# Hyena convolution and attention mixer with expert-choice mixture of experts

A Trainium2 kernel in Tile, and a series of changes to it. Each change is traced through the code, then its result is given.

The kernel projects 256 tokens through `w_in`, runs eight Hyena channel blocks (`hy_proj`, `filters`, `hy_mix`) and eight attention heads (`qkv_proj`, `qkv_post`, `attend`), then mixes both halves with `out_proj` and feeds a router and 16 experts. Operands of the input and output projections are split into high and low `float32r` parts, by `split`, `xload`, `hy_mix` and `attend`, and their products are summed in PSUM. The Python generators in `side` are advanced by `tick()` once per projection unit and in draining loops, so the order in which instructions are written interleaves post-processing with matmuls. Weights stream through ring pools whose tiles share the tag `w`; PSUM is divided into four `m` banks and two each of `ip0` and `ip1`. Tile derives the semaphores from reads and writes and hands out the slots of each tag in the order of first writes.

## The inputs

The reference program's inputs, by name, type and shape:

~~~text
x: float32 [1, 256, 2048]
w_in: float32 [2048, 4608]
b_in: float32 [4608]
hy_conv_w: float32 [3, 3072]
hy_conv_b: float32 [3072]
hy_ffn_w1: float32 [33, 64]
hy_ffn_b1: float32 [64]
hy_sin_f1: float32 [64]
hy_ffn_w2: float32 [64, 64]
hy_ffn_b2: float32 [64]
hy_sin_f2: float32 [64]
hy_ffn_w3: float32 [64, 4096]
hy_decay: float32 [2, 2, 1024]
hy_skip: float32 [2, 1024]
q_norm: float32 [128]
k_norm: float32 [128]
g_hy: float32 [1024]
g_attn: float32 [1024]
w_out: float32 [2048, 2048]
ln1_g: float32 [2048]
ln1_b: float32 [2048]
w_router: float32 [2048, 16]
b_router: float32 [16]
w_gate: float32 [16, 2048, 1536]
w_up: float32 [16, 2048, 1536]
w_down: float32 [16, 1536, 2048]
ln2_g: float32 [2048]
ln2_b: float32 [2048]
~~~

## The kernel

This version passes the check below.

~~~python
import itertools
import math
from contextlib import ExitStack
import numpy as np
import concourse.bass as bass
import concourse.tile as tile
from concourse import mybir
F32 = mybir.dt.float32
FR = mybir.dt.float32r
AF = mybir.ActivationFunctionType
ALU = mybir.AluOpType
AX = mybir.AxisListType
D = 2048
L = 256
KD = D // 128
HW = 1024
NCT = HW // 128
NH = 8
E = 16
FF = 1536
CAP = 32
EPS = 1e-6
ALPHA = 2.0 ** 0.25
SLOT = 3072
OUT_CHUNKS = [(0, 384), (384, 384), (768, 384), (1152, 384), (1536, 256), (1792, 256)]
EG = 2
MAGIC = 12582912.0
KL = OUT_CHUNKS[-1][0] // 128
RA = 3
RB = 4
RD = 4
RC_ = 2
NSPLIT = 4
AHEAD = 2
XCI = 3
XH = 0
PRE = (0, 1, 2)
AHD = (0,)
FSTEP = 3
F0 = 0
F1 = 1
F2 = 1
EXTRA = 4
Y2 = 2
HOT1 = 4
HOT2 = 14
WARM = 3
PI2 = [6.28125, 0.0019350051879882812, 3.0199159819e-07]
def constants():
    i = np.arange(128)
    tau = i + 0.5
    k = np.stack([i, 255 - i])
    th = 2.0 * math.pi * (k + 0.5) / 512.0
    ang = tau[:, None, None] * th[None]
    cf, sf = np.cos(ang), np.sin(ang)
    l = 2 * i[:, None] + np.arange(2)[None]
    al = l[:, :, None] * th[0][None, None]
    fc, fs = np.cos(al), np.sin(al)
    ic = np.cos(ang).transpose(2, 1, 0) / 256.0
    si = np.sin(ang).transpose(2, 1, 0) / 256.0
    f4 = np.float32
    inv = f4(1.0) / (f4(10000.0) ** (np.arange(0, 64, 2, dtype=f4) / f4(64)))
    tok = np.arange(L)
    rang = np.concatenate([(tok // 64).astype(f4)[:, None] * inv, (tok % 64).astype(f4)[:, None] * inv], 1)
    rc, rs = np.cos(rang), np.sin(rang)
    rc2 = np.concatenate([rc, rc], 1).reshape(2, 128, 128).transpose(1, 0, 2)
    rs2 = np.concatenate([-rs, rs], 1).reshape(2, 128, 128).transpose(1, 0, 2)
    t = np.linspace(0.0, 1.0, L, dtype=f4)
    nt = -t[l]
    mix = [cf, sf, fc, fs, ic, si, nt, rc2, rs2]
    mix = np.concatenate([m.reshape(128, -1).astype(f4) for m in mix], 1)
    w = f4(2.0 * math.pi) * np.arange(L, dtype=f4)[:, None] / f4(L)
    f = np.linspace(1e-4, 15, 16, dtype=f4)[None]
    emb = np.concatenate([t[:, None], np.cos(f * w), -np.sin(f * w)], 1).astype(f4)
    embt = emb[l.T.reshape(-1)].T
    sel = np.zeros((128, 16), f4)
    for g in range(4):
        sel[32 * g + np.arange(16), np.arange(16)] = 1.0
    base = np.concatenate([np.eye(128, dtype=f4), sel, np.tile(np.arange(1, 33, dtype=f4), (128, 1)),
                           np.ones((128, 1), f4), np.full((128, 1), ALPHA, f4)], 1)
    return np.ascontiguousarray(mix), np.ascontiguousarray(embt), np.ascontiguousarray(base)
def layout(i):
    c = np.ascontiguousarray
    n = {k: np.asarray(v) for k, v in i.items()}
    x = n["x"].reshape(L, D)
    o = {}
    o["mixc"], embt, o["base"] = constants()
    o["xt"] = c(x.T.reshape(KD, 128, L).transpose(1, 0, 2))
    o["xr"] = c(x.reshape(2, 128, D).transpose(1, 0, 2))
    dei = np.concatenate([np.arange(0, 128, 2), np.arange(1, 128, 2)])
    cols = []
    qo, ko, vo = 3 * HW, 3 * HW + 1024, 3 * HW + 1280
    cols += [ko + dei, ko + 128 + dei, vo + np.arange(128), vo + 128 + np.arange(128)]
    cols += [qo + h * 128 + dei for h in range(NH)]
    qkv = np.concatenate(cols)
    hy = np.concatenate([j * HW + ct * 128 + np.arange(128) for ct in range(NCT) for j in range(3)])
    perm = np.concatenate([hy, qkv])
    w = n["w_in"][:, perm].reshape(2, 8, 128, 12, 384)
    o["win"] = c(w.transpose(3, 0, 2, 1, 4).reshape(12, 2, 128, SLOT))
    o["bqkv"] = c(n["b_in"][qkv].reshape(1, 1536))
    hp = np.zeros((128, NCT, 18), np.float32)
    for j in range(3):
        s = slice(j * HW, (j + 1) * HW)
        hp[:, :, 5 * j] = n["b_in"][s].reshape(NCT, 128).T
        for m in range(3):
            hp[:, :, 5 * j + 1 + m] = n["hy_conv_w"][m, s].reshape(NCT, 128).T
        hp[:, :, 5 * j + 4] = n["hy_conv_b"][s].reshape(NCT, 128).T
    for m in range(2):
        hp[:, :, 15 + m] = n["hy_skip"][m].reshape(NCT, 128).T
    hp[:, :, 17] = n["g_hy"].reshape(NCT, 128).T
    ln = lambda v: v.reshape(KD, 128).T
    wr = n["w_router"].reshape(KD, 128, E).transpose(1, 0, 2)
    o["par"] = c(np.concatenate([ln(n["ln1_g"]), ln(n["ln1_b"]), wr.reshape(128, -1),
                                 np.broadcast_to(n["b_router"], (128, E)), n["g_attn"].reshape(NH, 128).T,
                                 hp.reshape(128, -1)], 1))
    nrm = []
    for g in (n["q_norm"], n["k_norm"]):
        nrm += [g[0::2], g[1::2], g[1::2], g[0::2]]
    o["nrm"] = c(np.concatenate(nrm).reshape(1, 512))
    ffn = np.concatenate([n["hy_ffn_w2"], n["hy_ffn_b1"][:, None], n["hy_sin_f1"][:, None],
                          n["hy_ffn_b2"][:, None], n["hy_sin_f2"][:, None]], 1)
    o["ffn"] = c(np.concatenate([ffn, ffn], 0))
    o["emb"] = c(np.concatenate([embt, n["hy_ffn_w1"]], 1))
    w3 = n["hy_ffn_w3"].reshape(64, 4, NCT, 128).transpose(2, 0, 1, 3).reshape(NCT, 64, 512)
    o["w3"] = c(np.concatenate([w3, w3], 1))
    o["dec"] = c(n["hy_decay"].reshape(4, NCT, 128).transpose(1, 0, 2).reshape(NCT, 1, 512))
    wo = n["w_out"].reshape(2, 8, 128, D)
    o["wo"] = c(np.concatenate([wo[:, :, :, a:a + b].transpose(0, 2, 1, 3).reshape(2, 128, 8 * b)
                                for a, b in OUT_CHUNKS], 2))
    for k in ("w_gate", "w_up"):
        o[k] = c(n[k].reshape(E, 8, 2, 128, FF).transpose(0, 1, 3, 2, 4).reshape(E, 8, 128, SLOT))
    o["w_down"] = c(n["w_down"].reshape(E, 12, 128, 8, 256).transpose(0, 3, 2, 1, 4).reshape(E, 8, 128, SLOT))
    o["rows"] = c(np.stack([n["ln1_g"], n["ln1_b"], n["ln2_g"], n["ln2_b"]]).reshape(1, 4 * D))
    return o
ORDER = ["mixc", "base", "xt", "xr", "win", "bqkv", "par", "nrm", "ffn", "emb", "w3", "dec", "wo",
         "w_gate", "w_up", "w_down", "rows"]
def body(tc, a, out, upto=None):
    nc = tc.nc
    V, S, G, T, Q = nc.vector, nc.scalar, nc.gpsimd, nc.tensor, nc.sync
    main = ExitStack()
    def bcast(ap, n, off=0):
        return bass.AP(tensor=ap.tensor, offset=ap.offset + off, ap=[[0, 128], [1, n]])
    per = main.enter_context(tc.tile_pool(name="per", bufs=1, side="left"))
    ring_a = main.enter_context(tc.tile_pool(name="ra", bufs=RA, side="left"))
    s1b = ExitStack()
    pb = s1b.enter_context(tc.tile_pool(name="pb", bufs=1, side="left"))
    s1a = ExitStack()
    pa = s1a.enter_context(tc.tile_pool(name="pa", bufs=1, side="left"))
    s1h = ExitStack()
    wk = s1h.enter_context(tc.tile_pool(name="wk", bufs=2, side="right"))
    psum = main.enter_context(tc.tile_pool(name="psum", bufs=2, space=bass.MemoryType.PSUM))
    rings = [ring_a]
    state = {"n": 0}
    def slot(dt=F32):
        p = rings[state["n"] % len(rings)]
        state["n"] += 1
        return p.tile([128, SLOT], dt, name="w", tag="w")
    def bank(shape, tag="m"):
        return psum.tile(shape, F32, name=tag, tag=tag, bufs=4 if tag == "m" else 2)
    def big(dt=F32):
        return per.tile([128, 4096], dt, name="big", tag="big", bufs=2)
    base = per.tile([128, 178], F32, name="base")
    par = per.tile([128, 456], F32, name="par")
    ident = base[:, 0:128]
    sel = base[:, 128:144]
    iota = base[:, 144:176]
    ones = base[:, 176:177]
    alpha = base[:, 177:178]
    g1, b1 = par[:, 0:16], par[:, 16:32]
    wr = par[:, 32:288].rearrange("p (k e) -> p k e", e=E)
    br = par[:, 288:304]
    g_att = par[:, 304:312]
    hp = par[:, 312:456].rearrange("p (c n) -> p c n", n=18)
    mh = per.tile([128, 8], F32, name="mh")
    V.memset(mh, -0.5)
    nb = per.tile([128, 2, 2], F32, name="nb")
    G.memset(nb, 1.0)
    def rsqrt(o, v, shape):
        G.tensor_tensor(o, v, mh[:, 0:1].to_broadcast(shape) if len(shape) == 2 else
                        mh[:, None, 0:1].to_broadcast(shape), op=ALU.pow)
    warm = wk.tile([128, 512], F32, name="warm", tag="dc", bufs=1)
    G.memset(warm, 0.0)
    pw = bank([128, 512])
    for _ in range(WARM):
        T.matmul(pw, warm[:, :128], warm, start=True, stop=True)
    emb = wk.tile([33, 320], F32, name="emb", tag="w3", bufs=2)
    ffn = wk.tile([128, 68], F32, name="ffn", bufs=1)
    pre = wk.tile([128, 8], F32, name="pre", tag="y", bufs=1)
    V.memset(pre, 0.0)
    S.activation(pre, pre, AF.Sin)
    xh = big(FR).rearrange("p (k t) -> p k t", t=L)
    xl = big(FR).rearrange("p (k t) -> p k t", t=L)
    wt = {}
    def load_win(i):
        wt[i] = []
        for h in range(2):
            t = slot()
            Q.dma_start(t, a["win"][i, h])
            wt[i].append(t)
    def xload(k, n, tag, bufs):
        s = wk.tile([128, 256 * n], F32, name="xs", tag=tag, bufs=bufs)
        Q.dma_start(s, a["xt"][:, k:k + n, :].rearrange("p k t -> p (k t)"))
        dh = xh[:, k:k + n, :].rearrange("p k t -> p (k t)")
        S.activation(dh, s, AF.Copy)
        V.tensor_tensor(xl[:, k:k + n, :].rearrange("p k t -> p (k t)"), s, dh.bitcast(F32), op=ALU.subtract)
    def split(src, n):
        h = pb.tile([128, 768], FR, name="sh", bufs=NSPLIT)
        l = pb.tile([128, 768], FR, name="sl", bufs=NSPLIT)
        S.activation(h[:, :n], src, AF.Copy)
        V.tensor_tensor(l[:, :n], src, h[:, :n].bitcast(F32), op=ALU.subtract)
        return h, l
    w0 = [slot()]
    def wpart(h, q, n):
        Q.dma_start(w0[h][:, q * 768:(q + n) * 768], a["win"][0, h, :, q * 768:(q + n) * 768])
    xload(0, 2, "t1", 1)
    wpart(0, 0, 1)
    xload(2, 2, "t2", 1)
    wpart(0, 1, 1)
    Q.dma_start(emb, a["emb"])
    Q.dma_start(ffn, a["ffn"])
    xload(4, 4, "gt", 2)
    wpart(0, 2, 2)
    xload(8, 4, "gt", 2)
    w0.append(slot())
    wpart(1, 0, 2)
    xload(12, 4, "pm", 1)
    wpart(1, 2, 2)
    wt[0] = w0
    Q.dma_start(par, a["par"])
    w1 = [slot(), slot()]
    Q.dma_start(w1[0], a["win"][1, 0])
    Q.dma_start(base, a["base"])
    mixc = wk.tile([128, 1538], F32, name="mixc", bufs=1)
    Q.dma_start(mixc, a["mixc"][:, 0:1538])
    wt[1] = w1
    tab = lambda n: mixc[:, n * 256:(n + 1) * 256].rearrange("p (a b) -> p a b", a=2)
    CF, SF, FC, FS, IC, IS = [tab(n) for n in range(6)]
    NT = mixc[:, 1536:1538]
    h2 = wk.tile([128, 2, 128], FR, name="h2", bufs=1)
    def sine(dst, ps, b, f, n):
        t = wk.tile([128, n], F32, name="sa", tag="hw", bufs=2)
        r = wk.tile([128, n], F32, name="sb", tag="hw", bufs=2)
        for i, p in enumerate(ps):
            V.tensor_scalar(t[:, i * 128:(i + 1) * 128], p, b, f, op0=ALU.add, op1=ALU.mult)
        V.tensor_scalar(r, t, 1.0 / (2.0 * math.pi), MAGIC, op0=ALU.mult, op1=ALU.add)
        V.tensor_scalar(r, r, -MAGIC, None, op0=ALU.add)
        for cst in PI2:
            V.scalar_tensor_tensor(t, r, -cst, t, op0=ALU.mult, op1=ALU.add)
        V.tensor_scalar(t, t, 3.1415925, -3.1415925, op0=ALU.min, op1=ALU.max)
        S.activation(dst, t, AF.Sin)
    def filter_mlp():
        p1 = bank([128, 128])
        for z in range(2):
            T.matmul(p1[64 * z:64 * z + 64, :], emb[:, 256:320], emb[:, 128 * z:128 * z + 128], start=True, stop=True)
        h1 = wk.tile([128, 128], F32, name="h1", tag="dc", bufs=1)
        sine(h1, [p1], ffn[:, 64:65], ffn[:, 65:66], 128)
        yield
        yield
        yield
        p2 = [bank([128, 128]) for _ in range(2)]
        for z in range(2):
            zs = slice(64 * z, 64 * z + 64)
            for q in range(2):
                T.matmul(p2[z][64 * q:64 * q + 64, :], ffn[zs, 0:64], h1[zs, :], start=True, stop=True)
        hf = wk.tile([128, 256], F32, name="hf", tag="sqy", bufs=1)
        sine(hf, p2, ffn[:, 66:67], ffn[:, 67:68], 256)
        hr = h2.rearrange("p z l -> p (z l)")
        S.activation(hr, hf, AF.Copy)
        V.tensor_tensor(hr[64:128], hf[64:128], hr[64:128].bitcast(F32), op=ALU.subtract)
        yield
        yield
    tabs = pa.tile([128, 2, 2, 2, 128], F32, name="tabs")
    def rope_tables():
        rcs = wk.tile([128, 2, 2, 128], F32, name="rcs", tag="t2", bufs=1)
        Q.dma_start(rcs.rearrange("p z a b -> p (z a b)"), a["mixc"][:, 1538:2050])
        nrm = wk.tile([128, 512], F32, name="nrm", tag="w3", bufs=2)
        Q.dma_start(nrm, bcast(a["nrm"], 512))
        for m in range(2):
            for z, tb_ in enumerate((rcs[:, 0], rcs[:, 1])):
                gsl = nrm[:, (2 * m + z) * 128:(2 * m + z + 1) * 128]
                G.tensor_tensor(tabs[:, m, z], tb_, gsl[:, None, :].to_broadcast([128, 2, 128]), op=ALU.mult)
    mxh = [p.tile([128, KD // 2, L], FR, name="mxh") for p in (pa, pb)]
    mxl = [p.tile([128, KD // 2, L], FR, name="mxl") for p in (pa, pb)]
    sqa = pa.tile([128, L], F32, name="sqa")
    sqh = pa.tile([128, L], F32, name="sqh")
    rr = per.tile([128, 2, 2], F32, name="rr")
    kT = pa.tile([128, 2, L], F32, name="kT")
    vt = pa.tile([128, 2, 2, 128], F32, name="vt")
    rsq = pa.tile([128, 2, NH], F32, name="rsq")
    nrsq = pa.tile([128, 2, NH], F32, name="nrsq")
    qts = {}
    def units(srcs, n, per_unit, mm):
        todo = [(t, u) for t in srcs for u in range(per_unit)]
        parts = {}
        def prep(i):
            if i < len(todo):
                t, u = todo[i]
                parts[i] = split(t[:, u * n:(u + 1) * n], n)
        for i in range(AHEAD):
            prep(i)
        for i in range(len(todo)):
            prep(i + AHEAD)
            mm(i, *parts.pop(i))
            yield
    def qkv_proj(i, box):
        ts = wt.pop(NCT + i)
        ps = [bank([128, 512], f"ip{t}") for t in range(2)]
        box.extend(ps)
        def mm(kp, h, l):
            for kk in range(2):
                k = 2 * kp + kk
                c = slice(kk * 384, (kk + 1) * 384)
                for t in range(2):
                    ts_ = slice(t * 128, (t + 1) * 128)
                    o = ps[t][:, :384]
                    T.matmul(o, xh[:, k, ts_], h[:, c], start=k == 0, stop=False)
                    T.matmul(o, xl[:, k, ts_], h[:, c], start=False, stop=False)
                    T.matmul(o, xh[:, k, ts_], l[:, c], start=False, stop=k == KD - 1)
        yield from units(ts, 768, 4, mm)
    def qkv_post(i, ps):
        bq = pa.tile([128, 384], F32, name="bq", bufs=1)
        Q.dma_start(bq, bcast(a["bqkv"], 384, i * 384))
        raw = pa.tile([128, 2, 3, 128], F32, name="raw", bufs=1)
        for t in range(2):
            if i < 2:
                vs = slice(256, 384) if i == 0 else slice(0, 128)
                V.tensor_tensor(vt[:, t, i, :], ps[t][:, vs], bq[:, vs], op=ALU.add)
            qs = slice(0, 256) if i == 0 else slice(128, 384) if i == 1 else slice(0, 384)
            n = (qs.stop - qs.start) // 128
            V.tensor_tensor(raw[:, t, :n].rearrange("p h d -> p (h d)"), ps[t][:, qs], bq[:, qs], op=ALU.add)
        ss = pa.tile([128, 2, 3], F32, name="ss", bufs=2)
        for t in range(2):
            for j in range(n):
                jk = pa.tile([128, 128], F32, name="jk", bufs=1)
                S.activation(jk, raw[:, t, j], AF.Square, accum_out=ss[:, t, j:j + 1])
        r = pa.tile([128, 2, 3], F32, name="r", bufs=2)
        V.tensor_scalar(ss[:, :, :n], ss[:, :, :n], 1.0 / 128.0, EPS, op0=ALU.mult, op1=ALU.add)
        rsqrt(r[:, :, :n], ss[:, :, :n], [128, 2, n])
        m = 1 if i == 0 else 0
        heads = [0, 1] if i == 0 else [0, 1] if i == 1 else [2, 3, 4] if i == 2 else [5, 6, 7]
        if m == 0:
            hs = slice(heads[0], heads[0] + n)
            V.tensor_scalar(rsq[:, :, hs], r[:, :, :n], 128.0 ** -0.5, None, op0=ALU.mult)
            V.tensor_scalar(nrsq[:, :, hs], r[:, :, :n], -(128.0 ** -0.5), None, op0=ALU.mult)
        rot = [None, None]
        for t in range(2):
            ta = pa.tile([128, 3, 128], F32, name="ta", bufs=2)
            tb = pa.tile([128, 3, 128], F32, name="tb", bufs=1)
            rot[t] = ta
            G.tensor_tensor(ta[:, :n], raw[:, t, :n], tabs[:, m, 0, t, None, :].to_broadcast([128, n, 128]),
                            op=ALU.mult)
            for z in range(2):
                V.tensor_tensor(tb[:, :n, z * 64:(z + 1) * 64], raw[:, t, :n, (1 - z) * 64:(2 - z) * 64],
                                tabs[:, m, 1, t, None, z * 64:(z + 1) * 64].to_broadcast([128, n, 64]),
                                op=ALU.mult)
            V.tensor_tensor(ta[:, :n], ta[:, :n], tb[:, :n], op=ALU.add)
            if m == 1:
                for j in range(2):
                    V.tensor_scalar(ta[:, j], ta[:, j], r[:, t, j:j + 1], None, op0=ALU.mult)
        for _ in range(Y2):
            yield
        gens = []
        for j in range(n):
            pt = bank([128, L])
            for t in range(2):
                T.transpose(pt[:, t * 128:(t + 1) * 128], rot[t][:, j, :], ident)
            if m == 1:
                dst = kT[:, j, :]
            else:
                dst = pa.tile([128, L], F32, name="qT", bufs=3)
                qts[heads[j]] = dst
                gens.append(attend(heads[j]))
            S.activation(dst, pt, AF.Copy)
        yield
        live = []
        while gens or live:
            if gens:
                live.append(gens.pop(0))
            for g in list(live):
                if next(g, None) is None:
                    live.remove(g)
            yield
    def attend(h):
        kv = h // 4
        qT = qts.pop(h)
        ps = bank([128, 2, L])
        for t in range(2):
            T.matmul(ps[:, t, :], qT[:, t * 128:(t + 1) * 128], kT[:, kv, :], start=True, stop=True)
        st = pa.tile([128, 2, 4], F32, name="st", bufs=2)
        V.tensor_reduce(st[:, :, 0], ps, axis=AX.X, op=ALU.max)
        V.tensor_tensor(st[:, :, 1], st[:, :, 0], nrsq[:, :, h], op=ALU.mult)
        p = pa.tile([128, 2, L], F32, name="p", bufs=2)
        for t in range(2):
            S.activation(p[:, t, :], ps[:, t, :], AF.Exp, bias=st[:, t, 1:2], scale=rsq[:, t, h:h + 1],
                         accum_out=st[:, t, 2:3])
        V.reciprocal(st[:, :, 3], st[:, :, 2])
        for t in range(2):
            V.tensor_scalar(p[:, t, :], p[:, t, :], st[:, t, 3:4], None, op0=ALU.mult)
        yield True
        pt = bank([128, 2, L])
        for kb in range(2):
            for t in range(2):
                T.transpose(pt[:, kb, t * 128:(t + 1) * 128], p[:, t, kb * 128:(kb + 1) * 128], ident)
        pT = pa.tile([128, 2, L], F32, name="pT", bufs=1)
        S.activation(pT, pt, AF.Copy)
        yield True
        po = bank([128, L])
        for kb in range(2):
            T.matmul(po, vt[:, kb, kv, :], pT[:, kb, :], start=kb == 0, stop=kb == 1)
        S.activation(mxh[1][:, h, :], po, AF.Copy, scale=g_att[:, h:h + 1])
        V.scalar_tensor_tensor(mxl[1][:, h, :], po, g_att[:, h:h + 1], mxh[1][:, h, :].bitcast(F32),
                               op0=ALU.mult, op1=ALU.subtract)
        if h == 0:
            S.activation(sqa, po, AF.Square)
        else:
            sq = pa.tile([128, L], F32, name="sq", bufs=1)
            S.activation(sq, po, AF.Square)
            G.tensor_tensor(sqa, sqa, sq, op=ALU.add)
    def filters(ct):
        for _ in range(F0 if ct else 0):
            yield
        gt = wk.tile([128, 2, 2, 2, 128], F32, name="gt", bufs=2)
        gts[ct] = gt
        w3 = wk.tile([128, 512], F32, name="w3", bufs=2)
        Q.dma_start(w3, a["w3"][ct])
        dc = wk.tile([128, 512], F32, name="dc", bufs=1)
        Q.dma_start(dc, bcast(a["dec"], 512, ct * 512))
        S.activation(dc, dc, AF.Abs)
        wh = wk.tile([128, 512], FR, name="wh", tag="hw", bufs=2)
        wl = wk.tile([128, 512], FR, name="wl", tag="hw", bufs=2)
        for _ in range(F1 if ct else 0):
            yield
        S.activation(wh, w3, AF.Copy)
        G.tensor_tensor(wl, w3, wh.bitcast(F32), op=ALU.subtract)
        for _ in range(F2 if ct else 1):
            yield
        pm = wk.tile([128, 2, 2, L], F32, name="pm", bufs=1)
        ph = [bank([128, 512]) for _ in range(2)]
        for z in range(2):
            T.matmul(ph[z], h2[:, z, :], wh, start=True, stop=False)
            T.matmul(ph[z], h2[:, z, :], wl, start=False, stop=True)
        for z in range(2):
            hw = wk.tile([128, 512], F32, name="hw", bufs=2)
            S.activation(hw, dc, AF.Exp, scale=NT[:, z:z + 1])
            V.tensor_tensor(hw, hw, ph[z], op=ALU.mult)
            if z == 0:
                G.memset(hw[0:1, 256:512], 0.0)
            G.tensor_tensor(pm[:, 0, z], hw[:, 0:256], hw[:, 256:512], op=ALU.add)
            G.tensor_tensor(pm[:, 1, z], hw[:, 0:256], hw[:, 256:512], op=ALU.subtract)
        for z, tb_ in enumerate((FC, FS)):
            for _ in range(FSTEP if z == 0 and ct else 1):
                yield
            pe = bank([128, 2, L])
            for p_ in range(2):
                T.matmul(pe[:, p_, :], tb_[:, p_, :], pm[:, z, p_, :], start=True, stop=True)
            ev = wk.tile([128, 2, 128], F32, name="ev", bufs=1)
            S.activation(ev.rearrange("p a b -> p (a b)"), pe[:, 0, :], AF.Copy)
            od = pe[:, 1, :].rearrange("p (a b) -> p a b", a=2)
            V.tensor_tensor(gt[:, :, z, 0, :], od, ev, op=ALU.add)
            if z == 0:
                V.tensor_tensor(gt[:, :, z, 1, :], ev, od, op=ALU.subtract)
            else:
                V.tensor_tensor(gt[:, :, z, 1, :], od, ev, op=ALU.subtract)
        done.add(ct)
    def conv(u, cti, o, dcol, y):
        cs = wk.tile([128, 2, 128], F32, name="cs", bufs=2)
        V.tensor_tensor(cs[:, 0, :], u[:, 128:256], u[:, 127::-1], op=ALU.add)
        V.tensor_tensor(cs[:, 1, :], u[:, 128:256], u[:, 127::-1], op=ALU.subtract)
        yield
        pt = bank([128, 2, 128])
        for z in range(2):
            T.transpose(pt[:, z, :], cs[:, z, :], ident)
        ct = wk.tile([128, 2, 128], F32, name="cst", bufs=2)
        S.activation(ct, pt, AF.Copy)
        yield
        pu = bank([128, 2, 2, 128])
        for z, tb_ in enumerate((CF, SF)):
            for kt in range(2):
                T.matmul(pu[:, z, kt, :], tb_[:, kt, :], ct[:, z, :], start=True, stop=True)
        gt = gts[cti]
        assert cti in done
        t1 = wk.tile([128, 2, 2, 128], F32, name="t1", bufs=1)
        t2 = wk.tile([128, 2, 2, 128], F32, name="t2", bufs=1)
        V.tensor_tensor(t1, pu, gt[:, o], op=ALU.mult)
        V.tensor_tensor(t2, pu, gt[:, o, ::-1], op=ALU.mult)
        V.tensor_tensor(t1[:, 0], t1[:, 0], t1[:, 1], op=ALU.subtract)
        G.tensor_tensor(t2[:, 0], t2[:, 0], t2[:, 1], op=ALU.add)
        yield
        pab = bank([128, 2, 128])
        for z, (rq, tb_) in enumerate(((t1, IC), (t2, IS))):
            for kt in range(2):
                T.matmul(pab[:, z, :], rq[:, 0, kt, :], tb_[:, kt, :], start=kt == 0, stop=kt == 1)
        V.scalar_tensor_tensor(y[:, 128:256], u[:, 128:256], dcol, pab[:, 0, :], op0=ALU.mult, op1=ALU.add)
        V.scalar_tensor_tensor(y[:, 0:128], u[:, 0:128], dcol, pab[:, 0, ::-1], op0=ALU.mult, op1=ALU.add)
        V.tensor_tensor(y[:, 128:256], y[:, 128:256], pab[:, 1, :], op=ALU.add)
        V.tensor_tensor(y[:, 0:128], y[:, 0:128], pab[:, 1, ::-1], op=ALU.subtract)
    def hy_proj(ct, box):
        ts = wt.pop(ct)
        pA = bank([128, 2, L], "ip0")
        pB = bank([128, 512], "ip1")
        os_ = [pA[:, 0, :], pA[:, 1, :], pB[:, :L]]
        box.extend(os_)
        def mm(kp, h, l):
            for kk in range(2):
                k = 2 * kp + kk
                for j in range(3):
                    c = slice(kk * 384 + j * 128, kk * 384 + (j + 1) * 128)
                    o = os_[j]
                    T.matmul(o, h[:, c], xh[:, k, :], start=k == 0 and j != 1, stop=False, skip_group_check=True)
                    T.matmul(o, h[:, c], xl[:, k, :], start=False, stop=False, skip_group_check=True)
                    T.matmul(o, l[:, c], xh[:, k, :], start=False, stop=k == KD - 1, skip_group_check=True)
        yield from units(ts, 768, 4, mm)
    def hy_mix(ct, os_):
        us = []
        for j in range(3):
            pd = wk.tile([128, L + 2], F32, name="pd", bufs=2)
            G.memset(pd[:, 0:L + 2:L + 1], 0.0)
            cc = lambda m: hp[:, ct, 5 * j + m:5 * j + m + 1]
            S.activation(pd[:, 1:L + 1], os_[j], AF.Identity, bias=cc(0))
            u = wk.tile([128, L], F32, name=f"u{j}", bufs=2)
            S.activation(u, pd[:, 1:L + 1], AF.Identity, bias=cc(4), scale=cc(2))
            V.scalar_tensor_tensor(u, pd[:, 0:L], cc(1), u, op0=ALU.mult, op1=ALU.add)
            V.scalar_tensor_tensor(u, pd[:, 2:L + 2], cc(3), u, op0=ALU.mult, op1=ALU.add)
            us.append(u)
        y = wk.tile([128, L], F32, name="y", bufs=1)
        yield from conv(us[0], ct, 0, hp[:, ct, 15:16], y)
        V.tensor_tensor(us[1], us[1], y, op=ALU.mult)
        y = wk.tile([128, L], F32, name="y", bufs=1)
        yield from conv(us[1], ct, 1, hp[:, ct, 16:17], y)
        V.tensor_tensor(us[2], us[2], y, op=ALU.mult)
        y = us[2]
        S.activation(mxh[0][:, ct, :], y, AF.Copy, scale=hp[:, ct, 17:18])
        V.scalar_tensor_tensor(mxl[0][:, ct, :], y, hp[:, ct, 17:18], mxh[0][:, ct, :].bitcast(F32),
                               op0=ALU.mult, op1=ALU.subtract)
        if ct == 0:
            G.tensor_tensor(sqh, y, y, op=ALU.mult)
        else:
            sq = wk.tile([128, L], F32, name="sqy", bufs=1)
            G.tensor_tensor(sq, y, y, op=ALU.mult)
            G.tensor_tensor(sqh, sqh, sq, op=ALU.add)
        if ct == NCT - 1:
            token_rms(sqh, 0)
    def token_rms(sq, z):
        pr = bank([128, 2])
        for t in range(2):
            T.matmul(pr[:, t:t + 1], sq[:, t * 128:(t + 1) * 128], ones, start=True, stop=True)
        V.tensor_scalar(rr[:, z], pr, 1.0 / HW, EPS, op0=ALU.mult, op1=ALU.add)
        rsqrt(rr[:, z], rr[:, z], [128, 2])
    pre = {}
    def ahead(pool):
        i = len(pre)
        w = pre["w_gate", i] = pool.tile([128, SLOT], F32, name="w", tag="w")
        Q.dma_start(w, a["w_gate"][0, i])
    gts, done = {}, set()
    side = []
    def tick():
        for g in list(side):
            if next(g, True):
                side.remove(g)
    def first_filters():
        yield
        yield from filter_mlp()
        yield from filters(0)
    for i in range(NCT + 4):
        if i == 1:
            Q.dma_start(wt[1][1], a["win"][1, 1])
        elif i:
            load_win(i)
        if i == NCT - 1:
            rope_tables()
        if i < NCT:
            side.append(first_filters() if i == 0 else filters(i))
        box = []
        for _ in hy_proj(i, box) if i < NCT else qkv_proj(i - NCT, box):
            tick()
        while len(side) > (1 if i == 0 else 0) and i < NCT + 3:
            tick()
        side.append(hy_mix(i, box) if i < NCT else qkv_post(i - NCT, box))
        if i == NCT:
            s1h.close()
            ring_b = main.enter_context(tc.tile_pool(name="rb", bufs=RB, side="right"))
        elif i > NCT and i - NCT - 1 in PRE:
            ahead(ring_b)
    res = big().rearrange("p (t d) -> p t d", t=2)
    Q.dma_start(res, a["xr"])
    for t in range(2):
        S.activation(res[:, t, :], res[:, t, :], AF.Copy, scale=ALPHA)
    gb_ = pa.tile([128, KD, E], F32, name="gb_", tag="raw", bufs=1)
    V.tensor_tensor(gb_, wr, b1[:, :, None].to_broadcast([128, KD, E]), op=ALU.mult)
    gw = wr
    V.tensor_tensor(gw, wr, g1[:, :, None].to_broadcast([128, KD, E]), op=ALU.mult)
    gs = pb.tile([128, 2, E], F32, name="gs")
    V.tensor_reduce(gs[:, 0, :], gw.rearrange("p k e -> p e k"), axis=AX.X, op=ALU.add)
    V.tensor_reduce(gs[:, 1, :], gb_.rearrange("p k e -> p e k"), axis=AX.X, op=ALU.add)
    rb = per.tile([128, 2, E], F32, name="rb")
    def router_consts():
        pc = bank([128, 2, E])
        T.matmul(pc.rearrange("p z e -> p (z e)"), ones.to_broadcast([128, 128]), gs.rearrange("p z e -> p (z e)"),
                 start=True, stop=True)
        V.tensor_copy(rb[:, 0, :], pc[:, 0, :])
        V.tensor_tensor(rb[:, 1, :], pc[:, 1, :], br, op=ALU.add)
    bs = per.tile([128, 2, 8, 6], F32, name="bs")
    pls = []
    def out_proj(half, c0, cn, ps):
        t_ = slot()
        Q.dma_start(t_[:, :8 * cn], a["wo"][half, :, 8 * c0:8 * (c0 + cn)])
        def mm(kp, h, l):
            for kk in range(2):
                k = 2 * kp + kk
                c = slice(kk * cn, (kk + 1) * cn)
                first, last = kp + kk == 0, kp == 3 and kk == 1
                for t in range(2):
                    ts_ = slice(t * 128, (t + 1) * 128)
                    o = ps[t][:, :cn]
                    T.matmul(o, mxh[half][:, k, ts_], h[:, c], start=first, stop=False)
                    T.matmul(o, mxl[half][:, k, ts_], h[:, c], start=False, stop=False)
                    T.matmul(o, mxh[half][:, k, ts_], l[:, c], start=False, stop=last)
        yield from units([t_], 2 * cn, 4, mm)
    def route_chunk(c0, cn):
        for k in range(c0 // 128, (c0 + cn) // 128):
            pt = bank([128, L])
            for t in range(2):
                T.transpose(pt[:, t * 128:(t + 1) * 128], res[:, t, k * 128:(k + 1) * 128], ident)
            rt = spare[:, k % 3]
            if k % 2 or k >= KL:
                S.activation(rt, pt, AF.Copy)
            else:
                V.tensor_copy(rt, pt)
            yield
            if k == 0:
                pls.append(bank([128, L]))
            if k < KL:
                T.matmul(pls[0][32 * (k % 4):32 * (k % 4) + 32, :], par[:, 32 + E * k:64 + E * k], rt, start=k < 4, stop=k >= KL - 4)
                continue
            for t in range(2):
                T.matmul(pls[1][:, t, :], rt[:, t * 128:(t + 1) * 128], gw[:, k, :], start=False, stop=k == KD - 1,
                         skip_group_check=True)
    def route_fold():
        lt = spare[:, 3]
        S.activation(lt, pls[0], AF.Copy)
        yield
        pls.append(bank([128, 2, E]))
        for t in range(2):
            T.matmul(pls[1][:, t, :], lt[:, t * 128:(t + 1) * 128], sel, start=t == 0, stop=False,
                     skip_group_check=True)
    for half in (0, 1):
        for ci, (c0, cn) in enumerate(OUT_CHUNKS):
            if half == 1 and ci == 0:
                while side:
                    tick()
                token_rms(sqa, 1)
                s1a.close()
                ring_d = main.enter_context(tc.tile_pool(name="rd", bufs=RD, side="right"))
            ps = [bank([128, 512], f"ip{t}") for t in range(2)]
            for _ in out_proj(half, c0, cn, ps):
                tick()
            if half == 0 and ci == 1:
                router_consts()
            if half == 0 and ci in AHD:
                ahead(ring_b)
            if half == XH and ci == XCI:
                room = big()
                spare = room[:, SLOT:].rearrange("p (n t) -> p n t", t=L)
                extra = pre["w_up", EXTRA] = room[:, :SLOT]
                Q.dma_start(extra, a["w_up"][0, EXTRA])
            for t in range(2):
                rs_ = res[:, t, c0:c0 + cn]
                V.scalar_tensor_tensor(rs_, ps[t][:, :cn], rr[:, half, t:t + 1], rs_, op0=ALU.mult, op1=ALU.add)
            if half == 1:
                while side:
                    tick()
                side.append(route_chunk(c0, cn) if ci < len(OUT_CHUNKS) - 2 else itertools.chain(
                    route_chunk(c0, cn), route_fold() if ci < len(OUT_CHUNKS) - 1 else ()))
                for q in range(c0 // 256, (c0 + cn) // 256):
                    for t in range(2):
                        V.bn_stats(bs[:, t, q, :], res[:, t, q * 256:(q + 1) * 256])
    while side:
        tick()
    s1b.close()
    pm_ = main.enter_context(tc.tile_pool(name="pm", bufs=1, side="left"))
    ring_c = main.enter_context(tc.tile_pool(name="rc", bufs=RC_, side="left"))
    rings[:] = [ring_b] * RB + [ring_d] * RD + [ring_a] * RA + [ring_c] * RC_
    state["n"] = len(pre) - 1
    def moments(bs, pre=None):
        mv = per.tile([128, 6, 2], F32, name="mv", bufs=2)
        for t in range(2):
            V.bn_aggr(mv[:, 0:2, t], bs[:, t])
        V.tensor_scalar(mv[:, 2], mv[:, 1], EPS, None, op0=ALU.add)
        G.tensor_tensor(mv[:, 3], mv[:, 2], mh[:, 0:2], op=ALU.pow)
        if pre:
            pre(mv)
        V.scalar_tensor_tensor(mv[:, 4], mv[:, 0], -1.0, mv[:, 3], op0=ALU.mult, op1=ALU.mult)
        return mv
    pg = pls[1]
    xn = res
    aff = per.tile([128, 2, E], F32, name="aff")
    def center(mv):
        V.tensor_scalar(mv[:, 5], mv[:, 0], -1.0, None, op0=ALU.mult)
        for t in range(2):
            V.scalar_tensor_tensor(aff[:, t], rb[:, 0], mv[:, 5, t:t + 1], pg[:, t], op0=ALU.mult, op1=ALU.add)
    mv = moments(bs, center)
    for t in range(2):
        V.scalar_tensor_tensor(aff[:, t], aff[:, t], mv[:, 3, t:t + 1], rb[:, 1], op0=ALU.mult, op1=ALU.add)
    sm = per.tile([128, 2, 3], F32, name="sm")
    V.tensor_reduce(sm[:, :, 0], aff, axis=AX.X, op=ALU.max)
    V.tensor_tensor(aff, aff, sm[:, :, 0:1].to_broadcast([128, 2, E]), op=ALU.subtract)
    S.activation(aff, aff, AF.Exp)
    V.tensor_reduce(sm[:, :, 1], aff, axis=AX.X, op=ALU.add)
    V.reciprocal(sm[:, :, 2], sm[:, :, 1])
    V.tensor_tensor(aff, aff, sm[:, :, 2:3].to_broadcast([128, 2, E]), op=ALU.mult)
    for q in range(4):
        for t in range(2):
            cs = slice(q * 512, (q + 1) * 512)
            S.activation(xn[:, t, cs], res[:, t, cs], AF.Identity, bias=mv[:, 4, t:t + 1], scale=mv[:, 3, t:t + 1])
    hot = bank([128, 512], "ip0")
    def warm_up(n, src):
        for _ in range(n):
            T.matmul(hot[:, :256], ident, src, start=True, stop=True)
    warm_up(HOT1, spare[:, (KD - 1) % 3])
    pf = bank([E, L])
    for t in range(2):
        T.transpose(pf[:, t * 128:(t + 1) * 128], aff[:, t, :], ident)
    at = pm_.tile([E, L], F32, name="at", tag="h")
    gtm = pm_.tile([E, L], F32, name="gtm", tag="g4")
    eqm = pm_.tile([E, L], F32, name="eqm", tag="hT")
    cg = pm_.tile([E, L], F32, name="cg", tag="xg")
    ce = pm_.tile([E, L], F32, name="ce", tag="sc", bufs=2)
    m8 = pm_.tile([E, 32], F32, name="m8")
    nq = pm_.tile([E, 1], F32, name="nq")
    src = pf
    for i in range(4):
        V.max(m8[:, 8 * i:8 * i + 8], src)
        if i < 3:
            V.match_replace(at, m8[:, 8 * i:8 * i + 8], src, -1.0)
            src = at
    V.tensor_scalar(gtm, pf, m8[:, 31:32], None, op0=ALU.is_gt, op1=ALU.add, accum_out=nq)
    V.tensor_scalar(eqm, pf, m8[:, 31:32], None, op0=ALU.is_equal)
    V.tensor_tensor_scan(cg, gtm, gtm, 0.0, op0=ALU.add, op1=ALU.bypass)
    V.tensor_tensor_scan(ce, eqm, eqm, nq[:, 0:1], op0=ALU.add, op1=ALU.bypass)
    G.tensor_tensor(cg, cg, gtm, op=ALU.mult)
    V.tensor_tensor(ce, ce, eqm, op=ALU.mult)
    warm_up(HOT2, par[:, :256])
    psl = bank([128, 2, E])
    for t in range(2):
        ts_ = slice(t * 128, (t + 1) * 128)
        T.matmul(psl[:, t, :], cg[:, ts_], ident[:E, :E], start=True, stop=False)
        T.matmul(psl[:, t, :], ce[:, ts_], ident[:E, :E], start=False, stop=True)
    slt = pm_.tile([128, 2, E], F32, name="slt")
    ohs = {}
    def onehot(g, src):
        oh = ohs[g] = pm_.tile([128, 2, EG, CAP], F32, name="oh", bufs=2)
        for t in range(2):
            V.tensor_tensor(oh[:, t], iota[:, None, :].to_broadcast([128, EG, CAP]),
                            src[:, t, EG * g:EG * (g + 1), None].to_broadcast([128, EG, CAP]), op=ALU.is_equal)
    onehot(0, psl)
    V.tensor_copy(slt, psl)
    xgs = {}
    gb = None
    n_exp = E if upto is None else int(upto)
    def gather(g, k):
        if k == 0:
            if g:
                onehot(g, slt)
            xgs[g] = pm_.tile([128, KD, EG * CAP], F32, name="xg", tag="xg")
        xg = xgs[g]
        pt = bank([128, EG * CAP])
        for t in range(2):
            T.matmul(pt, xn[:, t, k * 128:(k + 1) * 128],
                     ohs[g][:, t].rearrange("p e c -> p (e c)"), start=t == 0, stop=t == 1)
        if k % 2:
            S.activation(xg[:, k, :], pt, AF.Identity, bias=b1[:, k:k + 1], scale=g1[:, k:k + 1])
        else:
            V.tensor_scalar(xg[:, k, :], pt, g1[:, k:k + 1], b1[:, k:k + 1], op0=ALU.mult, op1=ALU.add)
    def row_tiles(r0):
        rows = slot()
        for z in range(4):
            G.dma_start(rows[32 * z:32 * z + 1, :1024], a["rows"][:, r0 * D + z * 1024:r0 * D + (z + 1) * 1024])
        def chunk(z, q, tag="m"):
            p = bank([128, 512], tag)
            p0 = 64 * z + 32 * (q // 2)
            T.matmul(p, alpha[p0:p0 + 1, :].to_broadcast([1, 128]), rows[p0:p0 + 1, q % 2 * 512:q % 2 * 512 + 512], start=True, stop=True,
                     tile_position=(p0, 0))
            return p
        return chunk
    accs = []
    def init_acc():
        acc = big().rearrange("p (t d) -> p t d", t=2)
        accs.append(acc)
        chunk = row_tiles(0)
        for q in range(4):
            cs = slice(q * 512, (q + 1) * 512)
            p = chunk(0, q)
            for t in range(2):
                V.tensor_tensor(acc[:, t, cs], xn[:, t, cs], p, op=ALU.mult)
            p = chunk(1, q)
            for t in range(2):
                V.tensor_tensor(acc[:, t, cs], acc[:, t, cs], p, op=ALU.add)
    def proj(e, nm, tag, step=None):
        xg = xgs[e // EG]
        c0 = (e % EG) * CAP
        p = bank([128, 512], tag)
        for s in range(8):
            w = pre.pop((nm, s), None)
            if w is None:
                w = slot()
                Q.dma_start(w, a[nm][e, s])
            if step:
                step(s)
            for kk in range(2):
                k = 2 * s + kk
                for j in range(4):
                    T.matmul(p[32 * j:32 * j + 32, :384], xg[:, k, c0:c0 + CAP],
                             w[:, kk * FF + j * 384:kk * FF + (j + 1) * 384], start=k == 0, stop=k == KD - 1)
        return p[:, :384]
    def expert(e):
        step = None
        if e == 0:
            for k in range(2):
                gather(0, k)
            def step(s):
                for k in (2 * s + 2, 2 * s + 3):
                    if k < KD:
                        gather(0, k)
        pg_ = proj(e, "w_gate", "ip0", step)
        h = pm_.tile([128, 384], F32, name="h")
        S.activation(h, pg_, AF.Silu)
        pu_ = proj(e, "w_up", "ip1")
        V.tensor_tensor(h, h, pu_, op=ALU.mult)
        g4 = pm_.tile([128, 2, 4, CAP], F32, name="g4", bufs=1)
        pt = bank([128, L])
        for t in range(2):
            V.tensor_scalar(g4[:, t], ohs[e // EG][:, t, e % EG, None, :].to_broadcast([128, 4, CAP]), aff[:, t, e:e + 1], None,
                            op0=ALU.mult)
            T.transpose(pt[:, t * 128:(t + 1) * 128], g4[:, t].rearrange("p q c -> p (q c)"), ident)
        sc = pm_.tile([128, L], F32, name="sc", bufs=2)
        S.activation(sc, pt, AF.Copy)
        if e == 0:
            init_acc()
        pt = bank([128, 3, 128])
        for c in range(3):
            T.transpose(pt[:, c, :], h[:, c * 128:(c + 1) * 128], ident)
        hT = pm_.tile([128, 3, 128], F32, name="hT")
        S.activation(hT, pt, AF.Copy)
        acc = accs[0]
        last = e == n_exp - 1
        for n in range(8):
            w = slot()
            pieces = [(0, 128), (128, 256)] if last and n == 7 else [(0, 256)]
            for a0, a1 in pieces:
                c3 = lambda v: v.rearrange("p (b c) -> p b c", c=256)[:, :, a0:a1]
                if len(pieces) > 1:
                    Q.dma_start(c3(w), c3(a["w_down"][e, n]))
                else:
                    Q.dma_start(w, a["w_down"][e, n])
                py = bank([128, L])[:, :a1 - a0]
                for c in range(3):
                    for j in range(4):
                        T.matmul(py[32 * j:32 * j + 32, :], hT[:, c, 32 * j:32 * j + 32], c3(w)[:, 3 * j + c, :],
                                 start=c == 0, stop=c == 2)
                ys = pm_.tile([128, L], F32, name="ys", bufs=2)[:, :a1 - a0]
                S.activation(ys, py, AF.Copy)
                po = bank([128, 2, L])[:, :, :a1 - a0]
                ds_ = slice(n * 256 + a0, n * 256 + a1)
                for t in range(2):
                    T.matmul(po[:, t, :], sc[:, t * 128:(t + 1) * 128], ys, start=True, stop=True)
                V.tensor_tensor(acc[:, :, ds_], acc[:, :, ds_], po, op=ALU.add)
                if last:
                    for t in range(2):
                        V.bn_stats(bs2[:, t, n + (a0 > 0), :], acc[:, t, ds_])
                    if a1 < 256 or n < 7:
                        V.tensor_tensor(acc[:, :, ds_], acc[:, :, ds_], gb[:, None, ds_].to_broadcast([128, 2, a1 - a0]),
                                        op=ALU.mult)
            if e % EG == EG - 1 and e + 1 < E:
                for k in (2 * n, 2 * n + 1):
                    gather(e // EG + 1, k)
    for e in range(n_exp):
        if e == n_exp - 1:
            room = big().rearrange("p (z d) -> p z d", d=D)
            st, gb = room[:, 0], room[:, 1]
            rw = slot(FR)[:, :D]
            G.memset(st, 0.0)
            for p0, r0, rn in ((0, 2, 2), (2, 2, 1), (32, 2, 2)):
                Q.dma_start(st[p0:p0 + rn, :], a["rows"].rearrange("o (r d) -> (o r) d", d=D)[r0:r0 + rn, :])
            S.activation(rw, st, AF.Copy)
            V.tensor_tensor(rw[32:34], st[32:34], rw[32:34].bitcast(F32), op=ALU.subtract)
            for q in range(4):
                p = bank([128, 512])
                T.matmul(p, ident[0:2, 0:1].to_broadcast([2, 128]), st[0:2, q * 512:(q + 1) * 512], start=True, stop=True)
                S.activation(gb[:, q * 512:(q + 1) * 512], p, AF.Copy)
            nb = pm_.tile([128, 2, 34], F32, name="nb", tag="oh", bufs=2)
            V.memset(nb, 0.0)
            V.memset(nb[:, :, 1:34:32], 1.0)
            bs2 = pm_.tile([128, 2, 9, 6], F32, name="bs2")
        expert(e)
    acc = accs[0]
    mv = moments(bs2)
    V.tensor_tensor(acc[:, :, D - 128:], acc[:, :, D - 128:], gb[:, None, D - 128:].to_broadcast([128, 2, 128]),
                    op=ALU.mult)
    nh = pm_.tile([128, 2], FR, name="nh")
    V.tensor_copy(nh, mv[:, 4])
    V.tensor_copy(nb[:, :, 0:33:32], nh.bitcast(F32)[:, :, None].to_broadcast([128, 2, 2]))
    V.tensor_tensor(nb[:, :, 2], mv[:, 4], nh.bitcast(F32), op=ALU.subtract)
    lead = pm_.tile([34, 2, 128], FR, name="lead2", tag="h")
    pt = bank([34, 2, 128], "ip1")
    for t in range(2):
        T.transpose(pt[:, t, :], nb[:, t, :], ident)
    V.tensor_copy(lead, pt)
    for t in range(2):
        for q in range(4):
            cs = slice(q * 512, (q + 1) * 512)
            p = bank([128, 512])
            T.matmul(p, lead[:, t, :], rw[0:34, cs], start=True, stop=True)
            V.scalar_tensor_tensor(acc[:, t, cs], acc[:, t, cs], mv[:, 3, t:t + 1], p, op0=ALU.mult, op1=ALU.add)
            Q.dma_start(out.rearrange("b (t p) d -> p (b t) d", p=128)[:, t, cs], acc[:, t, cs])
    main.close()
def _close(*st):
    for s in st:
        s.close()
def kernel(**inputs):
    import concourse.bacc as _bacc
    from concourse.bass_utils import run_bass_kernel_spmd as _run
    lay = layout(inputs)
    nc = _bacc.Bacc("TRN2", target_bir_lowering=False, num_devices=1)
    arrays, aps = {}, {}
    for name in ORDER:
        v = lay[name]
        arrays[f"in_{name}_dram"] = v
        aps[name] = nc.dram_tensor(f"in_{name}_dram", v.shape, mybir.dt.from_np(v.dtype), kind="ExternalInput").ap()
    out = nc.dram_tensor("out_0_dram", (1, L, D), F32, kind="ExternalOutput").ap()
    with tile.TileContext(nc) as tc:
        body(tc, aps, out)
    r = _run(nc, [arrays], core_ids=[0])
    return r.results[0]["out_0_dram"]
~~~

## The check

Each version is built for the chip and then run in the instruction-level simulator with its race detector on. The run must end, and the outputs must be finite and agree with the reference within bounds. A version can fail by a data race (a PSUM bank conflict among them), a semaphore race, a deadlock, NaN or inf, wrong values, a read of memory that it has not written, or a refusal by the build. The simulator fills memory that was never written with NaN and refuses most reads of bytes that still belong to an earlier tile. Tile gives a tile its slot at its first write; tiles of one tag take their slots in the order in which the code first writes them, while other ready work may be reordered; a deadlock over slots is found when the kernel is built.

## Change 1, to the kernel above

~~~diff
--- before.py
+++ after.py
@@ -45,6 +45,9 @@
 HOT1 = 4
 HOT2 = 14
 WARM = 3
+EMB = 1
+MX = 0
+M0 = 1
 PI2 = [6.28125, 0.0019350051879882812, 3.0199159819e-07]
 def constants():
     i = np.arange(128)
@@ -538,8 +541,6 @@
             sq = wk.tile([128, L], F32, name="sqy", bufs=1)
             G.tensor_tensor(sq, y, y, op=ALU.mult)
             G.tensor_tensor(sqh, sqh, sq, op=ALU.add)
-        if ct == NCT - 1:
-            token_rms(sqh, 0)
     def token_rms(sq, z):
         pr = bank([128, 2])
         for t in range(2):
~~~

The change adds the constants `EMB`, `MX` and `M0` and removes the call `token_rms(sqh, 0)` that `hy_mix` made when `ct == NCT - 1`. Two things are to be checked: whether `rr[:, 0]` is written before the `half == 0` updates of `res` read it as a scalar, and whether the names `EMB`, `MX` and `M0` leave every name that `body` uses unshadowed.

`rr` is one `[128, 2, 2]` tile in `per`. Only `token_rms` writes it, at `V.tensor_scalar(rr[:, z], pr, 1.0 / HW, EPS, ...)` and the `rsqrt` that follows. With the call in `hy_mix` gone, one call is left in `body`: `token_rms(sqa, 1)`, which runs when `half == 1 and ci == 0` and fills `rr[:, 1]`.

The loop takes `half == 0` first. After its first chunk, `V.scalar_tensor_tensor(rs_, ps[t][:, :cn], rr[:, half, t:t + 1], rs_, ...)` reads `rr[:, 0, 0:1]` with `t` 0. No memset, DMA or compute line has written those bytes, so there is no writer for the read to wait on. `sqh` is still summed over eight blocks, but nothing reads the finished sum.

`EMB`, `MX` and `M0` are module-level integers that `body` neither reads nor assigns; its own `emb` and `mixc` are other names, so nothing is shadowed. The first `half == 0` update of `res` therefore consumes unwritten memory, and on a chip leftover bytes would scale the whole Hyena half.

Verdict: it reads memory that it has not written, or goes out of bounds.

Result: the version read memory that it had not written, or went out of bounds.

~~~text
RuntimeError: Attempt to read data for sbuf tensor rr_136 (id: 34) accessed memory that's uninitialized
~~~

## Change 2, to the kernel above

~~~diff
--- before.py
+++ after.py
@@ -41,10 +41,17 @@
 F1 = 1
 F2 = 1
 EXTRA = 4
-Y2 = 2
+Y2 = 3
+Y3 = 2
+Y4 = 1
+PB = 2
+PTB = 1
 HOT1 = 4
 HOT2 = 14
 WARM = 3
+EMB = 1
+MX = 0
+M0 = 1
 PI2 = [6.28125, 0.0019350051879882812, 3.0199159819e-07]
 def constants():
     i = np.arange(128)
@@ -386,24 +393,26 @@
         ps = bank([128, 2, L])
         for t in range(2):
             T.matmul(ps[:, t, :], qT[:, t * 128:(t + 1) * 128], kT[:, kv, :], start=True, stop=True)
-        st = pa.tile([128, 2, 4], F32, name="st", bufs=2)
+        st = pa.tile([128, 2, 4], F32, name="st", bufs=PB)
         V.tensor_reduce(st[:, :, 0], ps, axis=AX.X, op=ALU.max)
         V.tensor_tensor(st[:, :, 1], st[:, :, 0], nrsq[:, :, h], op=ALU.mult)
-        p = pa.tile([128, 2, L], F32, name="p", bufs=2)
+        p = pa.tile([128, 2, L], F32, name="p", bufs=PB)
         for t in range(2):
             S.activation(p[:, t, :], ps[:, t, :], AF.Exp, bias=st[:, t, 1:2], scale=rsq[:, t, h:h + 1],
                          accum_out=st[:, t, 2:3])
         V.reciprocal(st[:, :, 3], st[:, :, 2])
         for t in range(2):
             V.tensor_scalar(p[:, t, :], p[:, t, :], st[:, t, 3:4], None, op0=ALU.mult)
-        yield True
+        for _ in range(Y3):
+            yield True
         pt = bank([128, 2, L])
         for kb in range(2):
             for t in range(2):
                 T.transpose(pt[:, kb, t * 128:(t + 1) * 128], p[:, t, kb * 128:(kb + 1) * 128], ident)
-        pT = pa.tile([128, 2, L], F32, name="pT", bufs=1)
+        pT = pa.tile([128, 2, L], F32, name="pT", bufs=PTB)
         S.activation(pT, pt, AF.Copy)
-        yield True
+        for _ in range(Y4):
+            yield True
         po = bank([128, L])
         for kb in range(2):
             T.matmul(po, vt[:, kb, kv, :], pT[:, kb, :], start=kb == 0, stop=kb == 1)
@@ -538,8 +547,6 @@
             sq = wk.tile([128, L], F32, name="sqy", bufs=1)
             G.tensor_tensor(sq, y, y, op=ALU.mult)
             G.tensor_tensor(sqh, sqh, sq, op=ALU.add)
-        if ct == NCT - 1:
-            token_rms(sqh, 0)
     def token_rms(sq, z):
         pr = bank([128, 2])
         for t in range(2):
@@ -558,7 +565,8 @@
             if next(g, True):
                 side.remove(g)
     def first_filters():
-        yield
+        for _ in range(M0):
+            yield
         yield from filter_mlp()
         yield from filters(0)
     for i in range(NCT + 4):
@@ -656,6 +664,8 @@
                 tick()
             if half == 0 and ci == 1:
                 router_consts()
+            if half == 0 and ci == 0:
+                token_rms(sqh, 0)
             if half == 0 and ci in AHD:
                 ahead(ring_b)
             if half == XH and ci == XCI:
~~~

The change makes yields and buffer counts in `attend` and `first_filters` constants, lengthens one wait in `attend` and, through `Y2`, one in `qkv_post`, and moves `token_rms(sqh, 0)` behind the first `out_proj` chunk. Two things are to be checked: whether each `p`, `st` and `pT` is last read before a later `attend` needs its slot, and whether `rr[:, 0]` is written from a complete `sqh` before `res` is updated with it.

`qkv_post` appends one head per round and advances `live` oldest first. With `Y3 = 2`, a head computes `p` and `st` in its round 1, idles in round 2, transposes `p` and writes `pT` in round 3, and runs its `po` matmuls in round 4. The third head starts in the first head's round 3, after those transposes in list order, so two `p` slots suffice. `st` is last read by the `V.tensor_scalar` before the first yield. In round 4 the older head reads `pT` before the next head writes the single slot. Across groups, the heads of `qkv_post(2)` finish at the second tick of `out_proj`, and those of `qkv_post(3)` start at the fifth.

`hy_mix(7)` has six yields and ends on the seventh of the eight ticks of `qkv_proj(0)`, so all eight squares are in `sqh`. `token_rms(sqh, 0)` stands behind the first chunk's matmuls and before its `V.scalar_tensor_tensor`, which reads `rr[:, 0]`. `pa`, which holds `sqh`, closes only at `half == 1`. Both places hold.

Verdict: it passes the check.

Result: the version passed the check.

## Change 3, on top of change 2

~~~diff
--- before.py
+++ after.py
@@ -219,26 +219,28 @@
     w0 = [slot()]
     def wpart(h, q, n):
         Q.dma_start(w0[h][:, q * 768:(q + n) * 768], a["win"][0, h, :, q * 768:(q + n) * 768])
-    xload(0, 2, "t1", 1)
-    wpart(0, 0, 1)
-    xload(2, 2, "t2", 1)
-    wpart(0, 1, 1)
-    Q.dma_start(emb, a["emb"])
-    Q.dma_start(ffn, a["ffn"])
-    xload(4, 4, "gt", 2)
-    wpart(0, 2, 2)
-    xload(8, 4, "gt", 2)
-    w0.append(slot())
-    wpart(1, 0, 2)
-    xload(12, 4, "pm", 1)
-    wpart(1, 2, 2)
+    for u, (tag, bufs) in enumerate([("t1", 1), ("t2", 1), ("gt", 2), ("gt", 2), ("pm", 1), ("t1", 1), ("t2", 1), ("gt", 2)]):
+        if u == 4:
+            w0.append(slot())
+        xload(2 * u, 2, tag, bufs)
+        wpart(u // 4, u % 4, 1)
+        if u == EMB:
+            Q.dma_start(emb, a["emb"])
+            Q.dma_start(ffn, a["ffn"])
     wt[0] = w0
+    w1 = [slot(), slot()]
+    def wnext(q, n):
+        Q.dma_start(w1[0][:, q * 768:(q + n) * 768], a["win"][1, 0, :, q * 768:(q + n) * 768])
+    wnext(0, 1)
     Q.dma_start(par, a["par"])
-    w1 = [slot(), slot()]
-    Q.dma_start(w1[0], a["win"][1, 0])
+    wnext(1, 1)
     Q.dma_start(base, a["base"])
     mixc = wk.tile([128, 1538], F32, name="mixc", bufs=1)
-    Q.dma_start(mixc, a["mixc"][:, 0:1538])
+    if MX == 0:
+        Q.dma_start(mixc, a["mixc"][:, 0:1538])
+    wnext(2, 2)
+    if MX == 1:
+        Q.dma_start(mixc, a["mixc"][:, 0:1538])
     wt[1] = w1
     tab = lambda n: mixc[:, n * 256:(n + 1) * 256].rearrange("p (a b) -> p a b", a=2)
     CF, SF, FC, FS, IC, IS = [tab(n) for n in range(6)]
~~~

The change loads `xt` and the first `win` tile in eight interleaved steps and splits the load of `w1[0]` into three pieces around `par`, `base` and `mixc`. Two things are to be checked: whether the `xload`, `wpart` and `wnext` pieces fill all of `xh`, `xl`, `w0` and `w1[0]`, and whether the reused `t1`, `t2`, `gt` and ring slots can be freed without a circular wait.

`u` runs 0 to 7, and `xload(2 * u, 2, tag, bufs)` covers `k` 0 to 15, all of the `KD` = 16 blocks. `wpart(u // 4, u % 4, 1)` writes four 768-column pieces into each of `w0[0]` and `w0[1]`, which is 3072 or `SLOT`; `w0.append(slot())` runs at `u == 4`, before the first `wpart(1, ...)`. `wnext(0, 1)`, `wnext(1, 1)` and `wnext(2, 2)` give 768, 768 and 1536 columns, also 3072. With `MX` 0 and `EMB` 1, `mixc`, `emb` and `ffn` are each loaded once. Every buffer is filled.

`t1` is reused at `u` 5, `t2` at 6, and the first of two `gt` slots at 7. Each reuse waits for the `S.activation` and `V.tensor_tensor` of an earlier `xload`, and, besides the first's output for the second, these need only a load that stands ahead on the same queue. `RA` is 3: `w0[0]`, `w0[1]` and `w1[0]` take the ring. `w1[1]` is first written at `i == 1`, after `hy_proj(0)` has issued every `split` of `w0[0]`. No wait points at later code, so no circle forms.

Verdict: it passes the check.

Result: the version passed the check.
